# A change to a kernel

A Trainium2 kernel in Tile. Each change is traced through the code before it is run; then its result is given, and at the end why.

## The inputs

From the reference program:

~~~python
D_MODEL = 1024
BATCH = 1
SEQ = 256
DEPTH = 1
HEAD_DIM = 64
N_HEADS_FOX = 8
N_HEADS_MOBA = 8
FOX_WIDTH = N_HEADS_FOX * HEAD_DIM
MOBA_WIDTH = N_HEADS_MOBA * HEAD_DIM
MIX_WIDTH = FOX_WIDTH + MOBA_WIDTH
IN_WIDTH = 3 * FOX_WIDTH + 3 * MOBA_WIDTH + N_HEADS_FOX
Q_BLOCK = 128
MOBA_BLOCK = 256
MOBA_TOPK = 3
MOBA_Q_CHUNK = 64
NUM_BUCKETS = 32
MAX_DISTANCE = 128
N_EXPERTS = 32
TOP_K = 4
D_EXPERT = D_MODEL
SWIGLU_LIMIT = 7.0
SWIGLU_ALPHA = 1.702
EXPERT_ROW_BLOCK = 128
RMS_EPS = 1e-6
D_FF = 2816
F_GROUPS = 4
F_GROUP_CH = 128
F_WIDTH = F_GROUPS * F_GROUP_CH
DA_HEADS = 4
DA_HEAD_DIM = 64
DA_V_DIM = 2 * DA_HEAD_DIM
QK_WIDTH = DA_HEADS * 2 * DA_HEAD_DIM
V_WIDTH = DA_HEADS * DA_V_DIM
GATE_WIDTH = 2 * D_MODEL
IN_WIDTH_2 = F_WIDTH + 2 * QK_WIDTH + V_WIDTH + GATE_WIDTH
REL_BUCKETS = 32
REL_MAX_DIST = 128
NORM_EPS = 1e-6
SUBLN_EPS = 1e-5
_drawn_inputs = setup_inputs
def setup_inputs(seed=0):
    out = dict(first_inputs(seed))
    for name, value in second_inputs(seed + 1).items():
        if name != "x":
            out[name + "_2"] = value
    return out
def setup_inputs(seed=0):
    import zlib
    import numpy as np
    out = dict(_drawn_inputs(seed))
    spreads = {}
    factors = {'g_post_ffn': 3.39,
     'b_router': 2.841,
     'b_gate_up': 8.0,
     'b_down': 8.0,
     'ffn1_norm_2': 6.884,
     'mix_norm_2': 4.402,
     'lambda_q2_2': 37.52,
     'lambda_k2_2': 200.0,
     'subln_g_2': 179.325,
     'ffn2_norm_2': 29.562,
     'final_norm_2': 22.516,
     'rel_bias_2': 7.101,
     'lambda_k1_2': 4.118}
    for name, (base, spread) in spreads.items():
        noise = np.random.default_rng([zlib.crc32(name.encode()), seed]).standard_normal(out[name].shape)
        drawn = base * np.exp(spread * noise) if base else spread * noise
        out[name] = jnp.asarray(drawn.astype(out[name].dtype))
    for name, factor in factors.items():
        out[name] = (out[name] * factor).astype(out[name].dtype)
    return out
~~~

## The kernel

This version passes the check below. Parts that the changes do not touch are left out, as marked.

~~~python
import numpy as np
from contextlib import ExitStack
import concourse.bass as bass
import concourse.tile as tile
from concourse import mybir
import concourse._compat as _compat
def _quiet(msg, *args, **kwargs):
    pass
_compat.warn_once_per_call_stack = _quiet
_compat.log.warn_once_per_call_stack = _quiet
try:
    bass.log.warn_once_per_call_stack = _quiet
# ... lines 13 to 20 left out
OP = mybir.AluOpType
ET = mybir.EngineType
PSUM = bass.MemoryType.PSUM
AX = mybir.AxisListType
T, D, KD = 256, 1024, 8
NE, SL = 32, 64
# ... lines 27 to 39 left out
def _consts():
# ... lines 41 to 43 left out
    iota = np.tile(np.arange(64), 2)[None, :] + np.zeros((128, 1))
# ... lines 45 to 78 left out
def build(tc, A, out, dbg=None):
# ... lines 80 to 83 left out
    keep = ctx.enter_context(tc.tile_pool(name="keep", bufs=1))
# ... lines 85 to 101 left out
    ident, ones, iota, sel3 = c1[:, 0:128], c1[:, 128:256], c1[:, 256:384], c1[:, 384:416]
# ... lines 103 to 107 left out
    def add(key, src, cols=4096, parts=128):
        plan.append((key, src, cols, parts))
    for n, js in (("ada", (0,)), ("win", (0,)), ("ada", (1,)), ("win", (1,)), ("ada", (2, 3)), ("small", ()),
                  ("win", (2, 5)), ("bexp", ()), ("ada", (4,)), ("win", (3,)), ("ada", (5, 6)), ("win", (4,)),
                  ("ada", (7,)), ("wout", (0,)), ("ada", (8, 9)), ("wout", (1,)), ("ada", (10, 11))):
# ... lines 113 to 147 left out
    def fill():
        while state["issued"] < len(plan):
            i = state["issued"]
            key, src, cols, parts = plan[i]
# ... lines 152 to 160 left out
            _, r, n = min(free)
# ... lines 162 to 176 left out
    def chunk(key):
        return tiles[index[key]]
    def release(key):
        i = index[key]
        tiles.pop(i)
        state["done"][i] = len(state["done"])
        fill()
    def split(pool, src, shape, tag, bufs, pattern=None):
# ... lines 185 to 247 left out
    pa = fa.enter_context(tc.tile_pool(name="pa", bufs=1, side="right"))
    fs = ExitStack()
    ps = fs.enter_context(tc.tile_pool(name="psa", bufs=2, space=PSUM))
# ... lines 251 to 253 left out
    pf8 = fh.enter_context(tc.tile_pool(name="pf8", bufs=1, side="right"))
# ... lines 255 to 259 left out
    oh = pa.tile([32, 384], F32, name="st", bufs=2)
# ... lines 261 to 321 left out
    def ada_sum(n, dst, b, row=None, tag="sc", bufs=2):
        row = ada_row.pop(0) if row is None else row
        pm = ps.tile([128, 2, 8], F32, name=tag, bufs=bufs)
        for i in range(2):
            nc.tensor.matmul(pm[:, i, 0:n], lhsT=row[:, 128 * i:128 * i + 128], rhs=sel4[:, 0:n], start=True,
                             stop=True, skip_group_check=True)
        nc.vector.tensor_add(dst, pm[:, :, 0:n], b)
    def sumsq_tile(pool, pst, src, k, n=KD, eng="act"):
        sq = pool.tile([128, T], F32, name="sq", bufs=3)
        nc.scalar.activation(sq, src, AF.Square)
        nc.tensor.matmul(pst, lhsT=ones, rhs=sq, start=(k == 0), stop=(k == n - 1), skip_group_check=True)
# ... lines 333 to 350 left out
    first = [ps.tile([128, 2, T], F32, name="vv", bufs=2) for _ in range(2)]
    first += [ps.tile([128, 2, T], F32, name="mm") for _ in range(2)]
    def first_products(n, k):
        wh, wl = ws.get()
        for j in range(4):
            s = slice(128 * j, 128 * j + 128)
# ... lines 357 to 371 left out
    def high(k):
        ht[k] = pa.tile([128, T], F32, name="sq", bufs=3)
        nc.scalar.activation(ht[k], xr[:, k], AF.Identity, bias=mod[:, k:k + 1], scale=gm[:, k:k + 1])
        nc.scalar.activation(hh[:, k], ht[k], AF.Copy)
# ... lines 376 to 399 left out
    def moba_table():
# ... lines 401 to 404 left out
        tb = pa.tile([8, 384], F32, name="st", bufs=2)
# ... lines 406 to 422 left out
    def proj_tile(st, p, bh, bl, kk=KD, ahead=True):
        for h in range(kk // 4):
            wh, wl = st.get()
            for i in range(4):
                k = 4 * h + i
                s = slice(128 * i, 128 * i + 128)
                mm3(p, wh[:, s], wl[:, s], bh[:, k], bl[:, k], k == 0, k == kk - 1)
            if ahead:
                st.ahead()
    def proj_tok(st, p, bh, bl, between=None):
        for k in range(KD):
            if between:
                between(k)
            wh, wl = st.get()
            for tt in range(2):
                s = slice(128 * tt, 128 * tt + 128)
                mm3(p[tt], bh[:, k, s], bl[:, k, s], wh, wl, k == 0, k == KD - 1)
            st.ahead()
        return p
    bg = keep.tile([128, 3072], BF, name="bg")
    def expert_bias(i):
        b = chunk(("bexp",)) if i < 8 else None
        s, r = zip(*((slice(384 * j, 384 * j + 384), rest[:, 384 * (j % 4):384 * (j % 4) + 384])
                     for j in (i, i - 1, i - 3)))
        if i < 8:
            nc.scalar.activation(bg[0:96, s[0]], b[0:96, s[0]], AF.Copy)
            nc.gpsimd.tensor_tensor(r[0][0:64], b[0:64, s[0]], bg[0:64, s[0]], op=OP.subtract)
        if 1 <= i < 9:
            nc.scalar.activation(bg[0:64, s[1]], r[1][0:64], AF.Copy)
# ... lines 452 to 454 left out
        if i == 7:
            release(("bexp",))
    def q_tile(n, j):
        p = ps.tile([128, T], F32, name="mm")
        proj_tile(ws, p, hh, hl)
        nc.scalar.activation(qT[n][:, j], p, AF.Copy, scale=0.125)
# ... lines 461 to 465 left out
    for j in range(2):
        nc.vector.tensor_copy(kT["a"][:, 2 * j:2 * j + 2], first[2 + j])
        nc.scalar.activation(qT["a"][:, 2 * j:2 * j + 2], first[j], AF.Copy, scale=0.125)
# ... lines 469 to 474 left out
    az = pa.tile([32, T], F32, name="sq", bufs=3)
# ... lines 476 to 479 left out
    nc.vector.scalar_tensor_tensor(az, z, -1.0, z, op0=OP.mult, op1=OP.max)
    nc.scalar.activation(az, az, AF.Exp, scale=-1.0)
    nc.vector.tensor_scalar(az, az, 1.0, None, op0=OP.add)
    nc.scalar.activation(az, az, AF.Ln)
    nc.vector.scalar_tensor_tensor(z, z, 0.0, az, op0=OP.min, op1=OP.subtract)
    def cum_of(hd):
        cum[hd] = pf8.tile([32, T], F32R, name="cumS", bufs=2)
        nc.scalar.activation(cum[hd], cum["A"], AF.Copy, scale=sel32[0:32, hd:hd + 1])
    def forget_a():
        p = ps.tile([128, 2, 32], F32, name="sc", bufs=2)
        for tt in range(2):
            nc.tensor.transpose(p[:, tt], z[:, 128 * tt:128 * tt + 128], ident[0:32, 0:32])
        nc.vector.tensor_copy(lfT, p)
    def forget_b():
        pc = ps.tile([32, T], F32, name="sc", bufs=2)
        for tt in range(2):
# ... lines 496 to 499 left out
        cum["A"] = pf8.tile([32, T], F32, name="z")
        nc.scalar.activation(hi, pc, AF.Copy)
        nc.vector.tensor_tensor(lo, pc, hi.bitcast(F32), op=OP.subtract)
        for i, o in ((0, cum["A"]), (3, cumB)):
# ... lines 504 to 514 left out
    for tt, p in enumerate(proj_tok(ws, [ps.tile([128, 512], F32, name="mm") for _ in range(2)], hh, hl, between)):
        nc.vector.tensor_copy(vt["a"][:, tt], p)
    PT = {}
    def head(h):
        return ("a", h) if h < 8 else ("b", h - 8)
    def scores(h):
# ... lines 521 to 529 left out
        for i, nk in enumerate((128, 256)):
            qs = slice(128 * i, 128 * i + 128)
            if fox:
                nc.tensor.matmul(p[:, i], lhsT=cs[:, qs], rhs=cumB, start=True, stop=False, skip_group_check=True)
            nc.tensor.matmul(p[:, i, 0:nk], lhsT=q[r0:r0 + 64, tl, qs], rhs=k[r0:r0 + 64, tl, 0:nk], start=not fox,
                             stop=True, skip_group_check=True)
# ... lines 536 to 551 left out
    def trans(h):
        s, _ = PT[h]
# ... lines 554 to 556 left out
        st_[h] = pa.tile([128, 384], F32, name="st", bufs=2)
        if h % 2 or h > 7:
            nc.scalar.activation(st_[h], pt, AF.Copy)
        else:
            nc.vector.tensor_copy(st_[h], pt)
    def pv(h):
        n, hd = head(h)
        _, sm = PT.pop(h)
        st = st_.pop(h)
# ... lines 566 to 569 left out
        o = slice(64 * (h % 2), 64 * (h % 2) + 64)
        v = vt[n][:, :, 64 * hd:64 * hd + 64]
        nc.tensor.matmul(pm_[:, 0, o], lhsT=st[:, 0:128], rhs=v[:, 0], start=True, stop=True, skip_group_check=True)
        nc.tensor.matmul(pm_[:, 1, o], lhsT=st[:, 128:256], rhs=v[:, 0], start=True, stop=False,
                         skip_group_check=True)
        nc.tensor.matmul(pm_[:, 1, o], lhsT=st[:, 256:384], rhs=v[:, 1], start=False, stop=True,
                         skip_group_check=True)
        for i in range(2):
            nc.vector.tensor_scalar(mx[:, i, o], pm_[:, i, o], sm[:, i:i + 1], None, op0=OP.mult)
    def mixT(j, tag="sc", bufs=2):
        _, mx = pmix.pop(j)
# ... lines 581 to 583 left out
        nc.scalar.activation(mh[:, j], pt, AF.Copy)
        nc.vector.tensor_tensor(ml[:, j], pt, mh[:, j].bitcast(F32), op=OP.subtract)
    proj_out("b")
    for h in range(8):
# ... lines 588 to 602 left out
        if h == 0:
            pvb = [ps.tile([128, 512], F32, name="vv", bufs=2) for _ in range(2)]
        if h < 2:
            for k in range(4 * h, 4 * h + 4):
# ... lines 607 to 609 left out
                for tt in range(2):
                    t_ = slice(128 * tt, 128 * tt + 128)
                    mm3(pvb[tt], hh[:, k, t_], hl[:, k, t_], wh, wl, k == 0, k == 7)
                ws.ahead()
        elif h < 4:
            q_tile("b", 2 * h - 3)
        elif h < 7:
# ... lines 617 to 637 left out
    def out_products(n):
        for _ in range(n):
# ... lines 640 to 643 left out
            s = slice(128 * tt, 128 * tt + 128)
# ... lines 645 to 660 left out
    def along(dst, col, tag="sc", bufs=2, cs=(0, 1)):
        for c in cs:
            p = ps.tile([128, 512], F32, name=tag, bufs=bufs)
            for i in range(4):
                nc.tensor.matmul(p[:, 128 * i:128 * i + 128], lhsT=col[:, 4 * c + i:4 * c + i + 1].to_broadcast(
                    [128, 128]), rhs=ident, start=True, stop=True, skip_group_check=True)
            if dst[0] is None or c and dst[1] is None:
                dst[c] = p
            elif len(dst) == 2:
                nc.scalar.activation(dst[c], p, AF.Copy)
            else:
                for i in range(2):
                    nc.scalar.activation(dst[2 * c + i], p[:, 256 * i:256 * i + 256], AF.Copy)
    def logits_rows(t, tag, bufs):
        p = ps.tile([128, T], F32, name=tag, bufs=bufs)[:, t]
        for i in range(2):
            for g in range(4):
                k = 4 * i + g
                nc.tensor.matmul(p[32 * g:32 * g + 32], lhsT=gain_["w"][:, k], rhs=xT[:, k, t], start=(i == 0),
                                 stop=(i == 1), skip_group_check=True)
        return p
    def logits_sum(dst, row):
        nc.tensor.matmul(dst, lhsT=row, rhs=sel3, start=True, stop=True, skip_group_check=True)
    for h in range(8, 17):
# ... lines 685 to 718 left out
        if h == 15:
            xt = pa.tile([128, 2, D], F32, name="qkb")
            nc.scalar.dma_start(xt, A["x"])
            lgk = keep.tile([128, KD, NE], F32, name="wr")
            xw = lgk[:, 4:6]
            p = logits_rows(slice(0, T), "sc", 2)
# ... lines 725 to 741 left out
    def ada_last(r, i):
        w = chunk(("ada", 10 + r))
        for g in range(4):
            k = 4 * i + g
            nc.tensor.matmul(pa_[32 * g:32 * g + 32], lhsT=cs32[:, k, 5 - r:37 - r], rhs=w[:, 512 * k:512 * k + 512],
                             start=(r + i == 0), stop=(r + i == 2), skip_group_check=True)
        if i:
            release(("ada", 10 + r))
# ... lines 750 to 767 left out
    def half(c):
        return slice(512 * c, 512 * c + 512)
# ... lines 770 to 779 left out
    def taken(tt, eng):
        for c in range(2):
            d, p = xT[:, 4 * c:4 * c + 4, 128 * tt:128 * tt + 128], flip.pop((tt, c))
            if eng[c] == "a":
                nc.scalar.activation(d, p, AF.Copy)
# ... lines 785 to 790 left out
    def gain_h2(tt):
        for i in range(4):
            s = slice(256 * i, 256 * i + 256)
            nc.gpsimd.tensor_mul(h2t[:, tt, s], xt[:, tt, s], gfb[i])
    gfb = [pa.tile([128, 256], F32, name="mix", bufs=4) for _ in range(4)]
    pl = ps.tile([128, 2, NE], F32, name="mix", bufs=1)
    posm = keep.tile([128, 2, NE], F32, name="posm")
    gate = keep.tile([128, 2, NE], F32, name="gate")
# ... lines 799 to 804 left out
    def logits_of(tt):
        t = slice(128 * tt, 128 * tt + 128)
# ... lines 807 to 849 left out
    rows = [pa.tile([128, 256], F32, name="sq", bufs=3) for _ in range(2)]
    for i in range(2):
        nc.scalar.activation(rows[i], pa_[:, 256 * i:256 * i + 256], AF.Copy)
    for tt in range(2):
# ... lines 854 to 858 left out
    for tt in range(2):
# ... lines 860 to 865 left out
    nc.tensor.matmul(pp[:, 0], lhsT=strict, rhs=mk[:, 0], start=True, stop=True, skip_group_check=True)
    nc.tensor.matmul(pp[:, 1], lhsT=ones, rhs=mk[:, 0], start=True, stop=False, skip_group_check=True)
    nc.tensor.matmul(pp[:, 1], lhsT=strict, rhs=mk[:, 1], start=False, stop=True, skip_group_check=True)
    pcnt = ps.tile([1, NE], F32, name="mm", bufs=2)
    for tt in range(2):
        nc.tensor.matmul(pcnt, lhsT=ones[:, 0:1], rhs=mk[:, tt], start=(tt == 0), stop=(tt == 1))
    m_, b_ = (t[:, 40:48].rearrange("p (j i) -> p i j", i=4) for t in (mod, b_ada))
    nc.vector.tensor_scalar(posm, mk, -BIG, BIG, op0=OP.mult, op1=OP.add)
    h2_rows(0)
    nc.vector.tensor_tensor(posm, posm, pp, op=OP.add)
    S0 = lgk[:, 4:8].rearrange("p (a b) e -> p a (b e)", a=2)
    for tt in range(2):
        nc.vector.tensor_scalar(S0[:, tt], iota[:, 0:SL], posm[:, tt, 0:1], None, op0=OP.is_equal)
# ... lines 879 to 886 left out
    for i in range(4):
        nc.tensor.matmul(pm[:, i], lhsT=rows[i // 2][:, 128 * (i % 2):128 * (i % 2) + 128], rhs=sel4[:, 0:2], start=True,
                         stop=True, skip_group_check=True)
    p = ps.tile([128, 4, 128], F32, name="pt", bufs=1)
    for tt in range(2):
        for k in range(KD):
            nc.tensor.matmul(p[:, k % 4, 64 * (k // 4):64 * (k // 4) + 64], lhsT=h2t[:, tt, 128 * k:128 * k + 128],
                             rhs=S0[:, tt], start=(tt + k == 0), stop=(tt == 1), skip_group_check=True)
    nc.vector.tensor_add(m_, pm, b_)
    nc.vector.tensor_mul(gtf, mod[:, 40:48], V("g_post_ffn"))
    dump("posm", posm)
# ... lines 898 to 901 left out
    xe = pe.tile([128, 4, 128], F32, name="xe", bufs=2)
    nc.scalar.activation(xe, p, AF.Copy)
    fs.close()
    ps = fm.enter_context(tc.tile_pool(name="pse", bufs=1, space=PSUM, reuse_waits="tile"))
    big = ExitStack()
    pacc = big.enter_context(tc.tile_pool(name="pacc", bufs=1, space=PSUM, side="right", reuse_waits="tile"))
    acc2 = [pacc.tile([128, 2, T], F32, name=f"acc{i}") for i in range(4)]
    acc = [acc2[k // 2][:, k % 2] for k in range(KD)]
    sel = pe.tile([128, NE], BF, name="sel")
    nc.vector.tensor_copy(sel, sel3)
    def onehot(e, S=None):
        made, S = S, pe.tile([128, 2, SL], F32, name="S", bufs=2) if S is None else S
        for tt in range(2):
            if made is None:
                nc.vector.tensor_scalar(S[:, tt], iota[:, 0:SL], posm[:, tt, e:e + 1], None, op0=OP.is_equal)
        return S
    def shifted(e, n):
# ... lines 919 to 927 stand in the diff
                                    gate[:, tt, e:e + 1], op0=OP.is_equal, op1=OP.mult)
        return S
    def slots(e, r):
        po = shifted(e, 32 + SL * r)
        S = pe.tile([128, 2, SL], F32, name="Sz", bufs=1)
        pair = pe.tile([128, 2, 128], F32, name="Sgz", bufs=1)
        for tt in range(2):
            nc.vector.tensor_scalar(S[:, tt], iota[:, 0:SL], po[:, tt:tt + 1], None, op0=OP.is_equal)
            nc.vector.tensor_scalar(pair[:, tt], iota, po[:, tt:tt + 1], gate[:, tt, e:e + 1], op0=OP.is_equal,
                                    op1=OP.mult)
        return S, pair
    def gather(S):
        p = ps.tile([128, 512], F32, name="rot", bufs=1)
        for tt in range(2):
            for h in range(2):
                nc.tensor.matmul(p[64 * h:64 * h + 64], lhsT=S[:, tt], rhs=h2t[:, tt, 512 * h:512 * h + 512],
                                 start=(tt == 0), stop=(tt == 1), skip_group_check=True)
        x = pe.tile([128, 512], F32, name="xg", bufs=1)
        nc.scalar.activation(x, p, AF.Copy)
# ... lines 947 to 957 stand in the diff
        w = pl8.tile([128, D], F32, name="wz", bufs=1)
        nc.sync.dma_start(w, src)
        return w
    def gate_up(e, x, p, ks):
        lse = sel[0:96, e:e + 1].to_broadcast([96, 32])
        for k in ks:
            w = chunk(("gu", e, max(k, 0) // 2)).rearrange("p (k f) -> p k f", k=2)
            for g in range(4):
                c = slice(512 * g, 512 * g + 512)
                if k < 0:
                    nc.tensor.matmul(p[32 * g:32 * g + 32], lhsT=lse, rhs=bg[0:96, c], start=True, stop=False,
                                     skip_group_check=True)
# ... lines 970 to 977 stand in the diff
        nc.scalar.activation(s, g, AF.Sigmoid, scale=1.702)
        nc.vector.tensor_scalar(l, p[64:128], 7.0, -7.0, op0=OP.min, op1=OP.max)
# ... lines 980 to 994 stand in the diff
                             stop=False, skip_group_check=True)
        for c in range(2):
            w = chunk(("dn", e, c)).rearrange("p (k f) -> p k f", k=4)
            for j in range(4):
                for g in range(4):
# ... lines 1000 to 1013 stand in the diff
        for tt in range(2):
            nc.vector.tensor_scalar(S[:, tt, 0:32], iota[:, 0:32], po[:, tt:tt + 1], None, op0=OP.is_equal)
        p = ps.tile([128, 2, T], F32, name="rot", bufs=1)
        for tt in range(2):
            for g in range(4):
                nc.tensor.matmul(p[32 * g:32 * g + 32, 0], lhsT=S[:, tt, 0:32], rhs=h2t[:, tt, T * g:T * g + T],
                                 start=(tt == 0), stop=(tt == 1), skip_group_check=True)
        x = pe.tile([128, T], F32, name="SgTz", bufs=1)
        nc.scalar.activation(x, p[:, 0], AF.Copy)
# ... lines 1023 to 1053 stand in the diff
            nc.tensor.transpose(p[:, j], a[:, 128 * j:128 * j + 128], ident)
# ... lines 1055 to 1065 stand in the diff
                                     start=True, stop=False, skip_group_check=True)
                else:
# ... lines 1068 to 1077 stand in the diff
                                 rhs=s[64 * o:64 * o + 64, :], start=False, stop=False, skip_group_check=True)
    bias2 = keep2.tile([128, 4, 2, T], F32, name="bias2")
    bscr = {}
    def buckets():
        pk = pl8.tile([128, T], I32, name="pk")
        pq = pl8.tile([128, 2], I32, name="pq")
        nc.gpsimd.dma_start(pk, bass.AP(tensor=A["pos"].tensor, offset=A["pos"].offset, ap=[[0, 128], [1, T]]))
        nc.gpsimd.dma_start(pq, A["pos"].rearrange("(a p) -> p a", p=128))
        bscr["b"] = bucket = pl8.tile([128, 2, T], BF, name="bucket")
        def hl(t, shape, nm):
            parts = []
            for i, (op, by) in enumerate(((OP.arith_shift_right, 12), (OP.bitwise_and, 4095))):
                ti = pl8.tile([128, 512], I32, name="aTz")[:, 0:shape[1]]
                nc.vector.tensor_scalar(ti, t, by, None, op0=op)
                if nm == "pk":
                    tf = pl8.tile([128, 512], F32, name=("yr", "wz")[i], bufs=1)[:, 0:T]
                else:
                    tf = pl8.tile(shape, F32, name=nm + str(i))
                nc.vector.tensor_copy(tf, ti)
                parts.append(tf)
            hi, lo = parts
# ... lines 1099 to 1101 left out
        rel = pl8.tile([128, 2, T], F32, name="rel", bufs=1)
        for a in range(2):
            r1 = pl8.tile([128, 512], F32, name="aTz")[:, 0:T]
# ... lines 1105 to 1107 left out
        n = pl8.tile([128, 2, T], F32, name="nrel")
# ... lines 1109 to 1114 left out
    def bias_step(b):
        m = pl8.tile([128, 2, T], U8, name="bm", bufs=1)
        nc.vector.tensor_scalar(m, bscr["b"], float(b), None, op0=OP.is_equal)
# ... lines 1118 to 1127 left out
    def ffn_pieces(n):
        gu_, dn_ = [], []
        for t in range(NFF):
            gu_.append([((n, "gu", t // 2), lambda c, t=t, i=i, h=h: c.rearrange("p (k n) -> p k n", k=KD)[
                :, 4 * h:4 * h + 4, 256 * i + 128 * (t % 2):256 * i + 128 * (t % 2) + 128],
                t % 2 == 1 and i == 1 and h == 1) for i in range(2) for h in range(2)])
            dn_.append([((n, "dn", t // 4), lambda c, t=t, h=h: c[:, 1024 * (t % 4) + 512 * h:
# ... lines 1135 to 1144 left out
        pieces += cols(("win2", j))
    for j in range(KD):
        pieces += [cols(("wf",), 4, KD)[j], cols(("wa",), 4, KD)[j]]
    pieces += by_half(cols(("wout2", 0))) + cols(("wout2", 1)) + ffn_pieces("ffn2")
    def gates():
        for tt in range(2):
            nc.scalar.activation(gate[:, tt], lg[:, tt], AF.Exp, bias=nm2[:, tt:tt + 1])
            nc.vector.scalar_tensor_tensor(gate[:, tt], gate[:, tt], 1.0, mk[:, tt], op0=OP.mult, op1=OP.mult,
                                           accum_out=gs[:, tt:tt + 1])
        nc.vector.reciprocal(gs, gs)
        for tt in range(2):
            nc.vector.tensor_scalar(gate[:, tt], gate[:, tt], gs[:, tt:tt + 1], None, op0=OP.mult)
        dump("gate", gate)
    gates()
# ... lines 1159 to 1165 stand in the diff
            close_ring()
            pl8 = fm.enter_context(tc.tile_pool(name="pl8", bufs=1, side="right", reuse_waits="tile"))
            buckets()
        if e == NE - 1:
            close_ring()
# ... lines 1171 to 1211 stand in the diff
        for _ in range(2):
            if steps and e >= 2:
                steps.pop(0)()
    full = [ET.PE, ET.Activation, ET.DVE, ET.SP]
    why = "a count of at most 256 tokens"
    v = nc.values_load(cnt[0:1, NE:NE + 1], engines=full, min_val=0, max_val=T, skip_runtime_bounds_check_because=why)
    with tc.If(v > 32 + SL):
        for e in range(NE):
            v = nc.values_load(cnt[0:1, e:e + 1], engines=full, min_val=0, max_val=T,
                               skip_runtime_bounds_check_because=why)
            with ExitStack() as st:
# ... lines 1223 to 1235 stand in the diff
            nc.scalar.activation(sq, acc2[k // 2], AF.Square)
            if 1 < k < KD - 1:
                nc.vector.tensor_add(sq, sq, sums)
            if k < KD - 1:
                sums = sq
    for n, q in enumerate((sums, sq)):
        for i in range(2):
            nc.tensor.matmul(pss, lhsT=ones, rhs=q[:, i], start=(n + i == 0), stop=(n + i == 2),
                             skip_group_check=True)
    ws.ahead(1)
    ws.ahead(2, nc.gpsimd)
    rs_y = keep.tile([128, KD, T], F32, name="bias8")[:, 0]
    v = pe.tile([128, 512], F32, name="xg", bufs=1)[:, 0:T]
    nc.vector.tensor_scalar(v, pss, 1.0 / D, 1e-6, op0=OP.mult, op1=OP.add)
# ... lines 1250 to 1256 left out
    pg = fb.enter_context(tc.tile_pool(name="pg", bufs=1, space=PSUM, reuse_waits="tile"))
    def begin(xh, xl, g, make_x, add, third):
        p = []
        pss = pg.tile([128, T], F32, name="ss", bufs=1)
        w = []
        sums = []
        def products(k):
            if k == 0:
                p[:] = [pg.tile([128, 2, T], F32, name="gu", bufs=3) for _ in range(2)]
            if k % 4 == 0:
                w[:] = [ws.get() for _ in range(4)]
            s = slice(128 * (k % 4), 128 * (k % 4) + 128)
# ... lines 1269 to 1271 left out
        def high(k):
            nc.scalar.activation(xh[:, k], xT[:, k], AF.Copy, scale=V(g, k))
        def low(*ks):
            for k in ks:
# ... lines 1276 to 1283 left out
        def sum_of(sq, start, stop):
            for i in range(2):
                nc.tensor.matmul(pss, lhsT=ones, rhs=sq[:, i], start=start and i == 0, stop=stop and i == 1,
                                 skip_group_check=True)
# ... lines 1288 to 1308 left out
        else:
            for k in range(KD + 2):
# ... lines 1311 to 1319 left out
                elif 3 < k < KD:
                    low(k - 2)
                elif k == KD:
# ... lines 1323 to 1334 left out
    def ffn(n, g, make_x, add):
# ... lines 1336 to 1347 left out
        def gu(t):
            p = pg.tile([128, 2, T], F32, name="gu", bufs=3)
# ... lines 1350 to 1359 left out
        def dn(ts):
            for h in range(2):
                w = [ws.get() for _ in ts]
                if len(ts) > 1 and h == 1:
                    ws.ahead(4)
                for i in range(4):
                    j = 4 * h + i
                    c = slice(128 * i, 128 * i + 128)
# ... lines 1368 to 1374 left out
        for t in range(2, NFF):
            gu(t)
            dn([t - 2])
        dn([NFF - 2, NFF - 1])
        fx.close()
        return pd
    def mixer(make_x):
        fx = ExitStack()
        pmx = fx.enter_context(tc.tile_pool(name="pmx", bufs=1, side="right", reuse_waits="tile"))
# ... lines 1384 to 1391 left out
        nc.gpsimd.dma_start(lam, A["lam"])
        nc.gpsimd.dma_start(dft, A["dft"])
# ... lines 1394 to 1399 left out
        def pt(evac):
            p = pg.tile([128, 2, T], F32, name="gu", bufs=3)[:, 0]
            proj_tile(ws, p, xh, xl)
            evac(p)
        def ptok(dst):
            p = [pg.tile([128, 512], F32, name="gu", bufs=3) for _ in range(2)]
            for tt, p in enumerate(proj_tok(ws, p, xh, xl)):
                nc.scalar.activation(dst[:, tt], p, AF.Copy, scale=rt[:, tt:tt + 1])
        att = {}
        def sc2(h, qt):
            pr = []
            sm = pmx.tile([128, 2], F32, name="sm2", bufs=3)
            nm = pmx.tile([128, 2], F32, name="nm2", bufs=3)
            pps = [ps_.tile([128, T], F32, name="sc", bufs=2) for _ in range(2)]
# ... lines 1414 to 1416 left out
            for m in range(2):
# ... lines 1418 to 1421 left out
                pr.append(s)
            nc.vector.reciprocal(sm, sm)
            nc.vector.tensor_mul(sm[:, 1:2], sm[:, 1:2], nlam)
            nc.vector.tensor_scalar(pr[0], pr[0], sm[:, 0:1], None, op0=OP.mult)
            nc.vector.scalar_tensor_tensor(pr[0], pr[1], sm[:, 1:2], pr[0], op0=OP.mult, op1=OP.add)
            att[h, qt] = pr[0]
        o8 = keep.tile([128, KD, T], F32R, name="bias8")
        oh, ol = o8[:, 0:4], o8[:, 4:8]
        at_, o_ = {}, {}
        def pa(h):
            p = ps_.tile([128, 2, T], F32, name="at", bufs=1)
# ... lines 1433 to 1436 left out
            at_[h] = pmx.tile([128, 2, T], F32, name="atT", bufs=2)
            nc.scalar.activation(at_[h], p, AF.Copy)
        def pb(h):
            at = at_.pop(h)
            po = ps_.tile([128, T], F32, name="ot", bufs=1)
            for kt in range(2):
                nc.tensor.matmul(po, lhsT=v2[:, kt, 128 * h:128 * h + 128], rhs=at[:, kt], start=(kt == 0),
                                 stop=(kt == 1), skip_group_check=True)
# ... lines 1445 to 1449 left out
        def pc(h):
            o, sq = o_.pop(h)
            po = pg.tile([128, T], F32, name="ss", bufs=1)
            nc.tensor.matmul(po, lhsT=ones, rhs=sq, start=True, stop=True, skip_group_check=True)
            ro = rstd_of(pmx, po, 128, 1e-5)
            nc.vector.tensor_mul(o, o, ro)
            nc.scalar.activation(oh[:, h], o, AF.Copy)
# ... lines 1457 to 1459 left out
        def fa(g):
            c = dft
            p = ps_.tile([128, 2, T], F32, name="at", bufs=1)
            for i in range(2):
                for tt in range(2):
                    nc.tensor.matmul(p[:, i], lhsT=u2[:, tt, 128 * g:128 * g + 128],
                                     rhs=c[:, 512 * i + T * tt:512 * i + T * tt + T], start=(tt == 0),
                                     stop=(tt == 1), skip_group_check=True)
            at_[g] = pmx.tile([128, 2, T], F32, name="atT", bufs=2)
            nc.scalar.activation(at_[g], p, AF.Copy)
        def fb(g):
            c, v = dft, at_.pop(g)
            po = ps_.tile([128, T], F32, name="ot", bufs=1)
            for i in range(2):
                nc.tensor.matmul(po, lhsT=c[:, 1024 + 128 * i:1152 + 128 * i], rhs=v[:, i], start=(i == 0),
                                 stop=(i == 1), skip_group_check=True)
            nc.scalar.activation(yh[:, g], po, AF.Copy)
# ... lines 1477 to 1479 left out
        def gate(j):
# ... lines 1481 to 1501 left out
        prt = ps_.tile([128, 2, T], F32, name="at", bufs=1)
        for tt in range(2):
# ... lines 1504 to 1514 left out
        for j in range(16):
            for f, *a in steps[j]:
                f(*a)
            gate(j)
# ... lines 1519 to 1526 left out
        def split_merged(nt):
            m = ms[nt]
            nc.scalar.activation(gh[:, nt], m[:, 0], AF.Copy)
            nc.gpsimd.tensor_tensor(gl[:, nt], m[:, 0], gh[:, nt].bitcast(F32), op=OP.subtract)
        for nt in range(KD):
            p = pg.tile([128, 2, T], F32, name="gu", bufs=3)
# ... lines 1533 to 1553 left out
    def out_proj(k):
        def second_half(t):
            wh, wl = ws.get()
            for i in range(4):
                s = slice(128 * i, 128 * i + 128)
                mm3(po[t], wh[:, s], wl[:, s], gh[:, 4 + i], gl[:, 4 + i], False, i == 3)
            ws.ahead()
        if k == 0:
            pp = [pg.tile([128, 2, T], F32, name="gu", bufs=3) for _ in range(2)]
            for t in range(4):
                po[t] = pp[t // 2][:, t % 2]
                wh, wl = ws.get()
                for i in range(4):
                    s = slice(128 * i, 128 * i + 128)
# ... lines 1568 to 1575 left out
        elif 1 < k < 6:
            po[k + 2] = pg.tile([128, 2, T], F32, name="gu", bufs=3)[:, 0]
            proj_tile(ws, po[k + 2], gh, gl, KD, k < 5)
        elif k == 6:
# ... lines 1580 to 1585 left out
    for k in range(KD):
        half_down(pd, k)
        if k % 2:
            sq = xsq[:, k - 1:k + 1]
            nc.scalar.activation(sq, xT[:, k - 1:k + 1], AF.Square)
            if k < KD - 1:
                nc.scalar.activation(xg[:, k], xT[:, k], AF.Copy, scale=V("final_norm_2", k))
# ... lines 1593 to 1595 left out
    pss = pg.tile([128, T], F32, name="ss", bufs=1)
    for n, sq in enumerate(sums):
        for i in range(2):
            nc.tensor.matmul(pss, lhsT=ones, rhs=sq[:, i], start=(n + i == 0), stop=(n + i == len(sums)),
                             skip_group_check=True)
# ... lines 1601 to 1606 left out
    for c in (slice(0, 1), slice(1, 3), slice(3, 5), slice(5, 8)):
# ... lines 1608 to 1622 left out
def _layout(inp):
# ... lines 1624 to 1654 left out
    a["w_gate_up"] = np.ascontiguousarray(f["w_gate_up"][0])
    a["w_down"] = np.ascontiguousarray(f["w_down"][0])
# ... lines 1657 to 1680 left out
~~~

## The check

Each version is built for the chip and then run in the instruction-level simulator with its race detector on. The run must end, and the outputs must be finite and agree with the reference within bounds. A version can fail by a data race, a semaphore race, a deadlock, NaN or inf, wrong values, a read of memory that it has not written, or a refusal by the build. The simulator fills memory that was never written with NaN and refuses most reads of bytes that still belong to an earlier tile. Tile gives a tile its slot at its first write; tiles of one tag take their slots in the order in which the code first writes them, while other ready work may be reordered; a deadlock over slots is found when the kernel is built.

## Change 1, to the kernel above

~~~diff
--- before.py
+++ after.py
@@ -919,9 +919,15 @@
         po = pe.tile([128, 2], F32, name="poz", bufs=2)
         nc.vector.tensor_scalar(po, posm[:, :, e], float(-n), None, op0=OP.add)
         return po
-    def gated(e, b):
+    def new(name):
+        return pe.tile([128, 4, 128], F32, name=name) if name == "aT" else pe.tile([128, 512], F32, name=name)
+    def gated2(e, S):
+        for tt in range(2):
+            nc.vector.tensor_scalar(S[:, tt], iota, posm[:, tt, e:e + 1], gate[:, tt, e:e + 1], op0=OP.is_equal,
+                                    op1=OP.mult)
+        return S
+    def gated(e, b, S):
         po = shifted(e, 32 * b) if b else posm[:, :, e]
-        S = pe.tile([128, 2, 128], F32, name="Sgz" if b else "Sg", bufs=1 if b else 2)
         for tt in range(2):
             nc.vector.tensor_scalar(S[:, tt].rearrange("p (g s) -> p g s", g=4),
                                     iota[:, None, 0:32].to_broadcast([128, 4, 32]), po[:, tt:tt + 1],
@@ -947,11 +953,10 @@
         return x
     def gatherT(x, r=0):
         return turn4(x, pl8.tile([128, 4, 128], F32, name="xez") if r else pe.tile([128, 4, 128], F32, name="xe", bufs=2))
-    def sgT(Sg, r=0):
+    def sgT(Sg, s):
         p = ps.tile([128, T], F32, name="rot", bufs=1)
         for tt in range(2):
             nc.tensor.transpose(p[:, 128 * tt:128 * tt + 128], Sg[:, tt], ident)
-        s = pe.tile([128, T], F32, name="SgT" + ("z" if r else ""), bufs=1 if r else 2)
         nc.scalar.activation(s, p, AF.Copy)
         return s
     def again(src):
@@ -970,8 +975,8 @@
                 else:
                     nc.tensor.matmul(p[32 * g:32 * g + 32], lhsT=x(k), rhs=w[:, k % 2, c], start=False,
                                      stop=(k == KD - 1), skip_group_check=True)
-    def act(p, z=""):
-        l = pe.tile([64, 512], F32, name="lq" + z)
+    def act(p, l):
+        l = l[0:64]
         g = pe.tile([128, 512], F32, name="glu", bufs=1)[0:64]
         nc.vector.tensor_scalar(g, p[0:64], 7.0, None, op0=OP.min)
         s = pe.tile([128, 512], F32, name="sig", bufs=1)[0:64]
@@ -980,15 +985,15 @@
         nc.vector.scalar_tensor_tensor(l, l, 1.0, g, op0=OP.add, op1=OP.mult)
         nc.vector.tensor_mul(l, l, s)
         return l
-    def actT(l, z=""):
+    def actT(l, at):
         p = ps.tile([128, 4, 64], F32, name="rot", bufs=1)
         for j in range(4):
             nc.tensor.transpose(p[:, j], l[:, 128 * j:128 * j + 128], ident[0:64, 0:64])
-        at = pe.tile([128, 4, 64], F32, name="aT" + z)
+        at = at[:, 0:2].rearrange("p a b -> p (a b)").rearrange("p (j s) -> p j s", j=4)
         nc.scalar.activation(at, p, AF.Copy)
         return at
-    def down(e, at, z=""):
-        p = ps.tile([128, 512], F32, name="h", bufs=3)[:, 0:T]
+    def down(e, at, p, y):
+        p, y = p[:, 0:T], y[:, 0:T]
         lse = sel[0:96, e:e + 1].to_broadcast([96, 32])
         for g in range(4):
             nc.tensor.matmul(p[32 * g:32 * g + 32], lhsT=lse, rhs=bg[0:96, 2048 + T * g:2048 + T * g + T], start=True,
@@ -1000,14 +1005,13 @@
                     nc.tensor.matmul(p[32 * g:32 * g + 32], lhsT=at[:, j, 32 * c:32 * c + 32],
                                      rhs=w[:, j, T * g:T * g + T], start=False, stop=(c == 1 and j == 3),
                                      skip_group_check=True)
-        y = pe.tile([128, T], F32, name="y" + z, bufs=1 if z else 2)
         nc.scalar.activation(y, p, AF.Copy)
         return y
-    def combine(y, s, stop=False, ks=range(KD)):
-        for k in ks:
+    def combine(y, s):
+        for k in range(KD):
             g, i = k // 2, k % 2
             nc.tensor.matmul(acc[k], lhsT=y[32 * g:32 * g + 32, 128 * i:128 * i + 128], rhs=s[32 * g:32 * g + 32, :],
-                             start=False, stop=stop, skip_group_check=True)
+                             start=False, stop=False, skip_group_check=True)
     def gather_z(e):
         po = shifted(e, 64)
         S = pe.tile([128, 2, SL], F32, name="Sz", bufs=1)
@@ -1023,31 +1027,33 @@
         for c in range(2):
             nc.tensor.transpose(p[:, 1, 128 * c:128 * c + 128], x[:, 128 * c:128 * c + 128], ident)
         nc.scalar.activation(xz, p[:, 1], AF.Copy)
-    def round_gate_up(e, xe):
-        pg = ps.tile([128, 512], F32, name="h", bufs=3)
-        pl_ = ps.tile([128, 512], F32, name="h", bufs=3)
+    def gate_up2(e, x, pg, pl_, ks, again_=False):
         lse = sel[0:96, e:e + 1].to_broadcast([96, SL])
-        for k in range(-1, KD):
+        for k in ks:
+            w = None if again_ else chunk(("gu", e, max(k, 0) // 2)).rearrange("p (k f) -> p k f", k=2)
             for i, p in enumerate((pg, pl_)):
-                wk = None if k < 0 else again(A["w_gate_up"][e, 128 * k:128 * k + 128, 1024 * i:1024 * i + 1024])
+                if k >= 0:
+                    wk = again(A["w_gate_up"][e, 128 * k:128 * k + 128, 1024 * i:1024 * i + 1024]) if again_ else \
+                        w[:, k % 2, 1024 * i:1024 * i + 1024]
                 for hf in range(2):
                     if k < 0:
                         c = 1024 * i + 512 * hf
                         nc.tensor.matmul(p[64 * hf:64 * hf + 64], lhsT=lse, rhs=bg[0:96, c:c + 512], start=True,
                                          stop=False, skip_group_check=True)
                     else:
-                        nc.tensor.matmul(p[64 * hf:64 * hf + 64], lhsT=xe[:, k % 4, 64 * (k // 4):64 * (k // 4) + 64],
+                        nc.tensor.matmul(p[64 * hf:64 * hf + 64], lhsT=x[:, k % 4, 64 * (k // 4):64 * (k // 4) + 64],
                                          rhs=wk[:, 512 * hf:512 * hf + 512], start=False, stop=(k == KD - 1),
                                          skip_group_check=True)
+    def act2(pg, pl_, l, at):
         g = pe.tile([128, 512], F32, name="glu", bufs=1)
         nc.vector.tensor_scalar(g, pg, 7.0, None, op0=OP.min)
         s = pe.tile([128, 512], F32, name="sig", bufs=1)
         nc.scalar.activation(s, g, AF.Sigmoid, scale=1.702)
-        nc.vector.tensor_mul(s, g, s)
-        l = pl8.tile([128, 512], F32, name="yr")
         nc.vector.tensor_scalar(l, pl_, 7.0, -7.0, op0=OP.min, op1=OP.max)
-        nc.vector.scalar_tensor_tensor(l, l, 1.0, s, op0=OP.add, op1=OP.mult)
-        return turn4(l, pl8.tile([128, 512], F32, name="aTz")[:, :].rearrange("p (a b) -> p a b", a=4))
+        nc.vector.scalar_tensor_tensor(l, l, 1.0, g, op0=OP.add, op1=OP.mult)
+        for c in (slice(0, 256), slice(256, 512)):
+            nc.vector.tensor_mul(l[:, c], l[:, c], s[:, c])
+        return turn4(l, at)
     def turn4(a, t):
         p = ps.tile([128, 4, 128], F32, name="rot", bufs=1)
         for j in range(4):
@@ -1055,11 +1061,13 @@
         for j in (0, 2):
             nc.scalar.activation(t[:, j:j + 2], p[:, j:j + 2], AF.Copy)
         return t
-    def round_down(e, at):
-        py = ps.tile([128, 512], F32, name="h", bufs=3)
+    def down2(e, at, py, y, again_=False):
         lse = sel[0:96, e:e + 1].to_broadcast([96, SL])
         for k in range(-1, KD):
-            wk = None if k < 0 else again(A["w_down"][e, 128 * k:128 * k + 128, :])
+            if again_ and k >= 0:
+                wk = again(A["w_down"][e, 128 * k:128 * k + 128, :])
+            elif k >= 0:
+                wk = chunk(("dn", e, k // 4)).rearrange("p (k f) -> p k f", k=4)[:, k % 4]
             for o in range(2):
                 if k < 0:
                     nc.tensor.matmul(py[64 * o:64 * o + 64], lhsT=lse, rhs=bg[0:96, 2048 + 512 * o:2560 + 512 * o],
@@ -1068,10 +1076,10 @@
                     nc.tensor.matmul(py[64 * o:64 * o + 64], lhsT=at[:, k % 4, 64 * (k // 4):64 * (k // 4) + 64],
                                      rhs=wk[:, 512 * o:512 * o + 512], start=False, stop=(k == KD - 1),
                                      skip_group_check=True)
-        y = pl8.tile([128, 512], F32, name="yr")
-        nc.scalar.activation(y, py, AF.Copy)
+        nc.scalar.activation(y[:, 0:256], py[:, 0:256], AF.Copy)
+        nc.vector.tensor_copy(y[:, 256:512], py[:, 256:512])
         return y
-    def round_combine(y, s):
+    def combine2(y, s):
         for dd in range(4):
             for o in range(2):
                 nc.tensor.matmul(acc[4 * o + dd], lhsT=y[64 * o:64 * o + 64, 128 * dd:128 * dd + 128],
@@ -1159,7 +1167,6 @@
     for i in range(4):
         nc.vector.memset(acc2[i], 0.0)
     onehot(0, S0)
-    pend = None
     fw = ExitStack()
     for e in range(NE):
         if e == 2:
@@ -1171,41 +1178,51 @@
             close_ring()
             pws = fw.enter_context(tc.tile_pool(name="pws", bufs=1, reuse_waits="tile"))
             ws = Stream(pws, pieces, 8)
-        Sg = gated(e, 0)
         S = onehot(e + 1) if e + 1 < NE else None
         v = nc.values_load(cnt[0:1, e:e + 1], engines=[ET.PE, ET.Activation, ET.DVE], min_val=0, max_val=T,
                            skip_runtime_bounds_check_because="a count of at most 256 tokens")
         xz = pe.tile([128, T], F32, name="xz")
         p0, p1, p2 = (ps.tile([128, 512], F32, name="h", bufs=3) for _ in range(3))
-        for j in range(4):
-            ks = range(-1 if j == 0 else 2 * j, 2 * j + 2)
-            gate_up(e, lambda k: xe[:, k % 4, 64 * (k // 4):64 * (k // 4) + 32], p0, ks)
-            with tc.If(v > 32):
-                gate_up(e, lambda k: xe[:, k % 4, 64 * (k // 4) + 32:64 * (k // 4) + 64], p1, ks)
+        parts = ((0,), (1,), (2,), (3,)) if e < 3 else ((0, 1), (2, 3))
+        for js in parts:
+            ks = range(-1 if js[0] == 0 else 2 * js[0], 2 * js[-1] + 2)
+            with tc.If(v > 32) as big_:
+                gate_up2(e, xe, p0, p1, ks)
                 with tc.If(v > SL):
-                    if j == 0:
+                    if js[0] == 0:
                         gather_z(e)
                     gate_up(e, lambda k: xz[:, 128 * (k % 2) + 32 * (k // 2):128 * (k % 2) + 32 * (k // 2) + 32], p2, ks)
-            release(("gu", e, j))
-            if j == 0 and S is not None:
+            with big_.Else():
+                gate_up(e, lambda k: xe[:, k % 4, 64 * (k // 4):64 * (k // 4) + 32], p0, ks)
+            for j in js:
+                release(("gu", e, j))
+            if js[-1] == 1 and S is not None:
                 x = gather(S)
-            if j == 1 and S is not None:
-                xn = gatherT(x)
-            if j == 2:
-                st = sgT(Sg)
-        l = act(p0)
-        if pend is not None:
-            combine(*pend)
-        y = down(e, actT(l))
-        pend = (y, st)
-        with tc.If(v > 32):
-            lz = act(p1, "z")
-            sz = sgT(gated(e, 1), 1)
-            combine(down(e, actT(lz, "z"), "z"), sz)
+        if S is not None:
+            xn = gatherT(x)
+        st = pe.tile([128, T], F32, name="SgT")
+        at, l, y = new("aT"), new("lin"), new("y")
+        Sg = pe.tile([128, 2, 128], F32, name="Sg")
+        with tc.If(v > 32) as big_:
+            sgT(gated2(e, Sg), st)
+            act2(p0, p1, l, at)
+        with big_.Else():
+            sgT(gated(e, 0, Sg), st)
+            actT(act(p0, l), at)
+        d = ps.tile([128, 512], F32, name="h", bufs=3)
+        with tc.If(v > 32) as big_:
+            down2(e, at, d, y)
+            combine2(y, st)
             with tc.If(v > SL):
-                lz = act(p2, "z")
-                sz = sgT(gated(e, 2), 1)
-                combine(down(e, actT(lz, "z"), "z"), sz)
+                az = pe.tile([128, 4, 128], F32, name="aTq")
+                actT(act(p2, new("lin")), az)
+                yz = pe.tile([128, 512], F32, name="yz")
+                down(e, az, ps.tile([128, 512], F32, name="h", bufs=3), yz)
+                combine(yz, sgT(gated(e, 2, pe.tile([128, 2, 128], F32, name="Sgz")),
+                                pe.tile([128, T], F32, name="SgTz")))
+        with big_.Else():
+            down(e, at, d, y)
+            combine(y, st)
         for j in range(2):
             release(("dn", e, j))
         xe = xn
@@ -1223,13 +1240,16 @@
                 for r in range(1, 4):
                     st.enter_context(tc.If(v > 32 + SL * r))
                     S, Sz = slots(e, r)
-                    az = round_gate_up(e, gatherT(gather(S), r))
-                    round_combine(round_down(e, az), sgT(Sz, r))
+                    xr_ = gatherT(gather(S), r)
+                    pr = [ps.tile([128, 512], F32, name="h", bufs=3) for _ in range(2)]
+                    gate_up2(e, xr_, *pr, range(-1, KD), True)
+                    at_ = act2(*pr, new("lin"), new("aT"))
+                    combine2(down2(e, at_, ps.tile([128, 512], F32, name="h", bufs=3), new("y"), True),
+                             sgT(Sz, pe.tile([128, T], F32, name="SgTz")))
     nc.scalar.preload_act_table_set(LNEXP)
     pss = ps.tile([128, T], F32, name="rot", bufs=1)
     sums = []
     for k in range(KD):
-        combine(*pend, True, (k,))
         if k % 2:
             sq = pe.tile([128, 512], F32, name=("sig", "xe", "xe", "glu")[k // 2], bufs=1 + (1 < k < 6))[
                 :, :].rearrange("p (i t) -> p i t", i=2)
~~~

### Trace

1. Hunks in order.
 - `gated` takes its tile. `new` gives "aT" as [128,4,128] and "lin"/"y" as [128,512]. `gated2` is a new 64-slot one-hot.
 - `sgT` takes its destination.
 - `act` writes `l[0:64]`.
 - `actT` writes a reshaped view of `at`, and `down` slices a passed `p` and `y`. `combine` loses `stop`.
 - `gate_up2`, `act2`, `down2` and `combine2` serve both ring chunks and reloads (`again_`).
 - The expert loop drops `pend`, groups chunks from e = 3, and branches with `Else`. Tags are h (3 PSUM slots), rot, aT, lin, y, Sg, SgT, aTq, yz, Sgz and SgTz.
 - The overflow loop takes pe tiles. The epilogue loses the last `combine`.

2. `gated2`: is `iota` wide enough? `iota` is 128 columns, `np.tile(np.arange(64), 2)`, so `S[:, tt]` [128,128] holds slots 0..63 twice. After `sgT`, partitions 64o..64o+63 are slots 0..63. `combine2` reads `s[64 * o:64 * o + 64, :]` and `y[64 * o:..., 128 * dd:...]` into `acc[4 * o + dd]`. Since `y` half o carries output columns 512o onward, acc index 4o+dd is column block 4o+dd. This agrees.

3. `gate_up2` indices. At k = -1, the bias goes with `start=True` to partitions 0..63 and 64..127 of each bank. At k = 3, the chunk is ("gu", e, 1), row 1, columns 1024i + 512hf. At k = 7, it is chunk 3, row 1, with `stop`. `gate_up` reads columns 512g of the same chunk, with g = 0,1 as gate and g = 2,3 as linear, which matches i = 0 and 1. `xe` uses 64 columns per k, filled by `gatherT` from expert 1 on and, for expert 0, by `nc.scalar.activation(xe, p, AF.Copy)`. Nothing unwritten is read here.

4. `act2` and `down2`. Row 64hf+slot, column 128j+p of `l` is feature 512hf+128j+p. `turn4` puts it at `t[p, j, 64hf+slot]`, and `down2` reads `at[:, k % 4, 64 * (k // 4):...]` for feature block k = 4hf+j. The weight is `chunk(("dn", e, k // 4))`, row k % 4, as in `down`. All four j of `at` are written by `t[:, j:j + 2]` for j = 0 and 2, so the v > 32 branch is whole.

5. Do the two evacuations in `down2` collide? `nc.scalar.activation(y[:, 0:256], py[:, 0:256], ...)` and `nc.vector.tensor_copy(y[:, 256:512], py[:, 256:512])` read one bank from two engines. The Trainium skill's PSUM page makes simultaneous same-bank reads an error. Tile's bank tracker orders two engines on a bank of one tensor, so the pair is serialised. Both operands are legal for their engines.

6. h slots for one expert: first writes in order are p0, p1, p2, d and, in the inner branch, one more. With three slots, d can take p0's, because p0 is last read by `act2` or `act` before `down2` or `down`. The inner tile can take p1's, last read by `act2`. p2 is read by `act(p2, ...)`. No tile waits for a later reader.

7. "lin" within v > SL: the second "lin" is first written after `turn4(l, at)` has finished the first. "SgTz" from `gather_z` is read by the transposes there, before the later `sgT`. "Sgz" is written by `gated` before `sgT` transposes it. These close by code order. A changed SBUF total cannot be formed; the printed tags change by little.

8. The v <= 32 branch. The call is `actT(act(p0, l), at)`, and its result is discarded. Inside `actT` the name is rebound locally: `at = at[:, 0:2].rearrange("p a b -> p (a b)").rearrange("p (j s) -> p j s", j=4)`. The view covers flat columns 0..255 of the 512-column tile, with element (j, s) at 64j + s. `nc.scalar.activation(at, p, AF.Copy)` writes those 256 columns only.
 Does the caller then pass that view on? No: it calls `down(e, at, d, y)` with the whole [128,4,128] tile. `down` rebinds only `p, y = p[:, 0:T], y[:, 0:T]`.

9. What `down` reads: `lhsT=at[:, j, 32 * c:32 * c + 32]` with row pitch 128.
 - j = 0: c = 0 gives flat 0..31 and c = 1 gives 32..63, written, and right.
 - j = 1: c = 0 gives flat 128..159, which `actT` wrote as j = 2. The value is wrong for weight row j = 1.
 - j = 2: flat 256..287 and 288..319. `actT` wrote nothing at or above 256.
 - j = 3: flat 384..447, also unwritten.
 Is there another writer of columns 256..511 on this path? `turn4(l, at)` writes them only in the sibling branch v > 32, which does not run for this expert. The slot "aT" then holds memory never written, or bytes of an earlier tile.

10. Is the branch taken? 256 tokens times 4 choices over 32 experts averages 32 per expert, so unless every expert has exactly 32 some have fewer; in every case at least one expert has v <= 32. The branch runs on any routing.

11. The v > SL branch has the same shape: `actT(act(p2, new("lin")), az)` fills flat 0..255 of "aTq", and `down(e, az, ...)` reads j = 2 and 3 at flat 256 and above. No line ever writes those columns of "aTq". This occurs only for an expert above 64 tokens, or is visible in the traced accesses of that tile.

12. `y` does not share the mistake. `down` writes `y[:, 0:T]`, and `combine` reads columns 128i..128i+127 for i = 0 and 1, within 256. The discarded return is harmless there.

13. Remaining places. `release(("gu", e, j))` follows both branches, and `dn` is released after both. Whether the ring holds two gu chunks from e = 3 rests on left-out lines. Removing `stop` from the last `combine`: the PSUM page says the last-matmul flag has no observable effect, and acc starts from `nc.vector.memset(acc2[i], 0.0)` with no start flag, so sums still build on zero.

14. Weighing. The layout mismatch of steps 8 and 9 is met in the first expert with at most 32 tokens, on every schedule. Its first form is a read of columns 256..511 of an "aT" tile that nobody wrote under that tile, ahead of any comparison of results. If the simulator counted the sibling branch's bytes as valid, the wrong j = 1 row would still spoil the values, or NaN would come out. The forecast is a refused read of unwritten or stale memory, with wrong values or NaN as the lesser alternatives.

Verdict before the run: it reads memory that it has not written, or goes out of bounds (chance of passing: 3 in 100).

### Result

The version read memory that it had not written, or went out of bounds.

~~~text
RuntimeError: Attempt to read data for sbuf tensor aT_2756 (id: 385) accessed memory that's potentially conflicting with
  - aT_2390 (line 923, 
~~~

## Trying a fix

Steps 8 and 9 found it: `aT_2756` is read in columns its `actT` never wrote, still `aT_2390`'s; line 923 is the allocation in `new`, and the message is cut there. Writing `at[:, :, 0:64]` supplies the layout `down` reads, and also cures step 11's "aTq".

~~~diff
--- before.py
+++ after.py
@@ -990,5 +990,5 @@
         for j in range(4):
             nc.tensor.transpose(p[:, j], l[:, 128 * j:128 * j + 128], ident[0:64, 0:64])
-        at = at[:, 0:2].rearrange("p a b -> p (a b)").rearrange("p (j s) -> p j s", j=4)
+        at = at[:, :, 0:64]
         nc.scalar.activation(at, p, AF.Copy)
         return at
~~~

`actT` now writes columns 0..63 of each of the four blocks, exactly what `down` reads for c = 0 and 1, so no foreign bytes are met and block j meets weight row j. No tile, tag or space total changes. The remaining risk is a second fault in the new branches, the ring grouping from e = 3 or the epilogue, hidden until now; the printed lines show none. Chance of passing: 83 in 100.

The patched version passed the check.

The patched version passed, which confirms the layout cure for the small branch on "aT"; it was not run on a chip. The patch cures the fault and gives up nothing of the change: no order, tile or branch is altered. The same line serves "aTq". Whether the inputs led an expert above 64 tokens is not shown, so that use is supported by the code alone.

## Why change 1 failed

The deciding rule, that the simulator refuses most reads of bytes that still belong to an earlier tile, comes from the stated check. Before the change, `actT` returned its own [128, 4, 64] tile and `down` read that result, so writer and reader shared one layout. By the code a chip would be harmed too (not run): j = 1 reads the block stored as j = 2, and j = 2 and 3 read columns that this expert's `actT` never wrote.

The trace in hindsight. The forecast was right. Steps 8 and 9 decided it, by setting the 256 columns written by `actT` against the pitch of 128 in `down`. The result settles step 9's doubt between memory never written and an earlier tile's bytes: an earlier tile of the tag "aT". The same fault on "aTq" in step 11 is not shown by the run, and the patched version cures it through the same line. The chunk ring in step 13 rested on left-out lines; the patched version keeps that grouping and passes.

To carry over. When a helper stops allocating its result and writes into a passed tile through a reshaped view, check whether the caller hands the view or the whole tile to the reader, and compare the flat offsets of both.
